# A change to a kernel

A Trainium2 kernel in Tile for eight cores. Each change is traced through the code before it is run; then its result is given, and at the end why.

## The inputs

From the reference program:

~~~python
D_MODEL = 1024
BATCH = 1
SEQ = 512
DEPTH = 2
RET_HEADS = 8
RET_DK = 64
RET_DV = 128
RET_CHUNK = 128
RET_THETA = 10000.0
DSA_HEADS = 8
DSA_DIM = 64
ROT_DIM = DSA_DIM // 4
ROPE_THETA = 500000.0
IDX_HEADS = 4
IDX_DIM = 64
TOPK_MAX = 256
Q_BLOCK = 128
RWKV_HEADS = 8
RWKV_DIM = 64
DECAY_LORA = 64
AAA_LORA = 64
GATE_LORA = 128
RWKV_GN_EPS = 64e-5
D_FF = 2816
RMS_EPS = 1e-6
NEG_INF = -1e30
N_BRANCH = 3
RET_WIDTH = RET_HEADS * RET_DV
DSA_WIDTH = DSA_HEADS * DSA_DIM
RWKV_WIDTH = RWKV_HEADS * RWKV_DIM
RET_SIZES = (RET_HEADS * RET_DK, RET_HEADS * RET_DK, RET_HEADS * RET_DV, RET_HEADS * RET_DV)
DSA_SIZES = (DSA_HEADS * DSA_DIM, DSA_DIM, DSA_DIM, IDX_HEADS * IDX_DIM, IDX_DIM, IDX_HEADS)
RWKV_SIZES = (RWKV_WIDTH, RWKV_WIDTH, RWKV_WIDTH, DECAY_LORA, AAA_LORA, GATE_LORA)
GATE_COLS = N_BRANCH * D_MODEL
GROUP_SIZES = (sum(RET_SIZES), sum(DSA_SIZES), sum(RWKV_SIZES), GATE_COLS)
N_IN = sum(GROUP_SIZES)
~~~

The reference program's inputs, by name, type and shape, before any split over the cores:

~~~text
x: bfloat16 [1, 512, 1024]
norm_ffa: bfloat16 [2, 1024]
ffa_w_in: bfloat16 [2, 1024, 5632]
ffa_w_out: bfloat16 [2, 2816, 1024]
norm_mix: bfloat16 [2, 1024]
w_in: bfloat16 [2, 1024, 8900]
rwkv_mu: bfloat16 [2, 1792]
rwkv_w0: bfloat16 [2, 512]
rwkv_w2: bfloat16 [2, 64, 512]
rwkv_a0: bfloat16 [2, 512]
rwkv_a2: bfloat16 [2, 64, 512]
rwkv_g2: bfloat16 [2, 128, 512]
rwkv_k_k: bfloat16 [2, 512]
rwkv_k_a: bfloat16 [2, 512]
rwkv_r_k: bfloat16 [2, 8, 64]
rwkv_ln_w: bfloat16 [2, 512]
rwkv_ln_b: bfloat16 [2, 512]
p_ret: bfloat16 [2, 1024, 1024]
p_dsa: bfloat16 [2, 512, 1024]
p_rwkv: bfloat16 [2, 512, 1024]
w_out: bfloat16 [2, 1024, 1024]
norm_ffb: bfloat16 [2, 1024]
ffb_w_in: bfloat16 [2, 1024, 5632]
ffb_w_out: bfloat16 [2, 2816, 1024]
norm_final: bfloat16 [1024]
~~~

## The kernel

This version passes the check below. Parts that the changes do not touch are left out, as marked.

~~~python
import numpy as np
import ml_dtypes
import concourse.bass as bass
from concourse import mybir
from concourse.kernels.custom_comms.mesh import tile_mesh_einops_device
BF = mybir.dt.bfloat16
F32 = mybir.dt.float32
AF = mybir.ActivationFunctionType
OP = mybir.AluOpType
AX = mybir.AxisListType
W8 = ("core_a", "core_b", "hbm")
G8 = [list(range(8))]
T, D, L = 512, 1024, 2
FS = 352
HT = 256
EPS = 1e-6
NEG = -1e30
BIG = float(np.float32(ml_dtypes.bfloat16(1e30)))
C_RQ, C_RK, C_RV, C_RG = 0, 64, 128, 256
C_R, C_K, C_WA, C_G, C_V, C_DV = 384, 448, 512, 640, 768, 832
C_DK, C_KI, C_GATE, C_DQ, C_QI, C_W = 896, 960, 1024, 1408, 1920, 2176
NCOL = 2180
# ... lines 23 to 33 left out
def _tables():
    bf = ml_dtypes.bfloat16
    t = {}
    eye = np.eye(128, dtype=np.float32)
# ... lines 38 to 45 left out
    C = np.concatenate([rc.T, rc.T], 0)
    S = np.concatenate([-rs.T, rs.T], 0)
    t["ropeC"] = np.concatenate([C, C * 0.125], 0).astype(bf)
    t["ropeS"] = np.concatenate([S, S * 0.125], 0).astype(bf)
    perm = np.zeros((128, 128), np.float32)
# ... lines 51 to 55 left out
    C = np.ones((64, T))
    S = np.zeros((64, T))
# ... lines 58 to 63 left out
    perm = np.zeros((128, 128), np.float32)
    for m in range(128):
        d = m % 64
        if d < 16:
            perm[m - d + (d + 8) % 16, m] = 1
    t["permD"] = perm.astype(bf)
    own = np.array([[(j // 32) * 256 + 32 * c + j % 32 for j in range(64)] for c in range(8)])
# ... lines 71 to 77 stand in the diff
    t["decay"] = np.stack([np.where(rel >= 0, np.exp(lg[c] * np.maximum(rel, 0)), 0.0) for c in range(8)]).astype(np.float32)
    i = np.arange(128)
    lo = (i[None, :] < i[:, None]).astype(np.float32)
    t["mA"] = lo.astype(bf)
    t["mE"] = np.concatenate([lo.T, (i[:, None] <= i[None, :]).astype(np.float32)], 1).astype(bf)
    lv = []
    for l in range(7):
        b = 1 << l
# ... lines 86 to 92 stand in the diff
    nc = tc.nc
    V, A, PE, P, SP = nc.vector, nc.scalar, nc.tensor, nc.gpsimd, nc.sync
# ... lines 95 to 97 left out
    tabs = {k: nc.inline_tensor(v, name="tb_" + k) for k, v in _tables().items()}
    probe = globals().get("_probe")
# ... lines 100 to 109 left out
    with const as cp, wts as wp, act as ap, one as op_, psA as pa, psB as pb:
        def mmt(shape=(128, 2, HT), dt=F32):
            return pa.tile(list(shape), dt, name="mm", tag="mm")
        def hdt(shape, dt=F32):
            return pb.tile(list(shape), dt, name="hd", tag="hd")
        xin = cp.tile([128, 4, 128], BF, name="xin")
        SP.dma_start(out=xin[:], in_=ins["x"][0, :, :].rearrange("(a p) d -> p a d", p=128))
        ct = {}
# ... lines 118 to 129 left out
        ident = ct["identb"]
        W = {}
# ... lines 132 to 157 left out
            g2 = wp.tile([128, 64], BF, name="g2", tag="g2")
# ... lines 159 to 176 left out
            wm = wp.tile([128, 8, NCOL], BF, name="wm", tag="wm", bufs=1)
# ... lines 178 to 202 left out
            pd = wp.tile([128, 4, 128], BF, name="pd", tag="pd", bufs=1)
# ... lines 204 to 212 left out
        identf = ct["identf"]
        load_ffn(0, "a")
        load_small(1)
# ... lines 216 to 222 stand in the diff
        ctab("cscore", BF, True)
# ... lines 224 to 230 left out
        onesb = cp.tile([128, 1], BF, name="onesb")
# ... lines 232 to 240 left out
        xr = [cp.tile([128, HT], F32, name=f"xr{h}") for h in range(2)]
# ... lines 242 to 252 left out
        def send_a(h, g):
            m = ap.tile([128, HT + 6], BF, name="msg", tag=f"msg{h}")
            P.memset(m[:, 0:2], 0.0)
            sq = ap.tile([128, HT], BF, name="sq", tag=f"sq{h}")
            A.activation(sq[:], xr[h][:], AF.Square)
            A.activation(m[:, 2 : HT + 2], xr[h][:], AF.Copy, scale=g)
            return m, sq
        def send_b(h, msq):
            m, sq = msq
            ps = hdt([128, 2])
            for j in range(2):
                PE.matmul(ps[:, j : j + 1], sq[:, 128 * j : 128 * j + 128], onesb[:], start=True, stop=True)
            V.tensor_copy(m[:, HT + 2 : HT + 4], ps[:])
            V.tensor_tensor(out=m[:, HT + 4 : HT + 6], in0=ps[:], in1=m[:, HT + 2 : HT + 4], op=OP.subtract)
            xg = ap.tile([128, 8, HT + 6], BF, name="xg", tag=f"xg{h}")
            gather(xg[:], m[:], "R p f -> S p R f", f"h{h}")
            return xg
        def send_x(h, g):
            return send_b(h, send_a(h, g))
        def stat_a(xg, h):
            ss = ap.tile([128, 2], F32, name="ss", tag=f"ss{h}")
            V.tensor_reduce(out=ss[:], in_=xg[:, :, HT + 2 : HT + 6].rearrange("p r (q t) -> p t r q", q=2), axis=AX.XY, op=OP.add)
            rt = ap.tile([128, 2], F32, name="rt", tag=f"rt{h}")
            rsq(rt[:], ss[:], 2, 1.0 / D, EPS)
            return rt
        def stat_b(rt, h):
            ps = hdt([128, HT])
            for j in range(2):
                PE.matmul(ps[:, 128 * j : 128 * j + 128], rt[:, j : j + 1].to_broadcast([128, 128]), identf[:], start=True, stop=True)
            rb = ap.tile([128, HT], F32, name="rb", tag=f"rb{h}")
            A.activation(rb[:], ps[:], AF.Copy)
            return rb
        def stat(xg, h):
            return stat_b(stat_a(xg, h), h)
        class Ffn:
            def __init__(self, l, s, h):
                self.wi, self.wo, self.h = W["ffi", l, s], W["ffo", l, s], h
                self.xg, self.acts, self.ps = xs[h], [], {}
# ... lines 291 to 299 left out
                g = ap.tile([128, HT], F32, name="fg", tag="fg", bufs=2)
# ... lines 301 to 303 left out
                u = ap.tile([128, HT], F32, name="fu", tag="fu", bufs=2)
# ... lines 305 to 325 left out
            def sum(self):
                h = self.h
                ps = hdt([128, HT])
                for r in range(8):
                    PE.matmul(ps[:], ident[:], self.rcv[:, r, :], start=(r == 0), stop=(r == 7))
# ... lines 331 to 337 stand in the diff
                    rt0 = stat_a(f0.xg, 0)
# ... lines 339 to 341 left out
                    if pend:
                        pend[0].sum()
                        msq = send_a(1, pend[1])
# ... lines 345 to 369 left out
                    if gn is not None:
                        msq = send_a(0, gn)
                    f1.ev(2)
                    f1.out(0)
                    if gn is not None:
                        xs[0] = send_b(0, msq)
                    for b in range(1, 4):
# ... lines 377 to 386 stand in the diff
            om = op_.tile([128, 14], F32, name="om", tag="om")
            V.tensor_scalar(out=om[:], in0=pf[:], scalar1=-1.0, scalar2=1.0, op0=OP.mult, op1=OP.add)
# ... lines 389 to 391 left out
            V.tensor_scalar(out=ka1[:], in0=pf[:, 10:11], scalar1=-0.5, scalar2=1.0, op0=OP.mult, op1=OP.add)
# ... lines 393 to 404 stand in the diff
                    V.tensor_copy(xo[:, :, 64 * d + 32 * h : 64 * d + 32 * h + 32], xg[:, :, bass.ds(pidv * 32 + 2, 32)])
            def projF(c0, h, prev=0):
                ps = mmt((128, HT + prev))
                for k in range(8):
                    PE.matmul(ps[:], wm[:, k, c0 : c0 + 128], xgs[h][:, k, 2 - prev : HT + 2], start=(k == 0), stop=(k == 7))
                return ps
            kT = op_.tile([65, T], BF, name="kT", tag="kT")
            kiT = op_.tile([128, T], BF, name="kiT", tag="kiT")
# ... lines 413 to 415 left out
            P.memset(kT[64:65, :], 1.0)
# ... lines 417 to 425 stand in the diff
                V.tensor_tensor(out=t1[:], in0=k0[:], in1=C[:, sl(h)], op=OP.mult)
                t2 = ap.tile([128, HT], BF, name="dk2", tag="dk2")
                V.tensor_tensor(out=t2[:], in0=p2[:], in1=S[:, sl(h)], op=OP.mult)
# ... lines 429 to 435 stand in the diff
                return tmp
            def shift_b(dst, ps, tmp, mucol, a, b):
                V.scalar_tensor_tensor(out=dst, in0=ps[a:b, 0:HT], scalar=pf[a:b, mucol : mucol + 1], in1=tmp[a:b, :], op0=OP.mult, op1=OP.add)
# ... lines 439 to 446 left out
            eL = op_.tile([64, T], F32, name="eL", tag="eL")
# ... lines 448 to 452 left out
            WU = op_.tile([128, 4, 128], BF, name="WU", tag="WU")
            QcT = op_.tile([64, 4, 64], F32, name="QcT", tag="QcT")
            Nc = op_.tile([64, 4, 64], F32, name="Nc", tag="Nc")
            Rt = op_.tile([64, T], BF, name="Rt", tag="Rt")
            yw = [None, None]
            def rwkv_a(h):
                s = sl(h)
                ps = projF(C_WA, h, 1)
                wa = ap.tile([128, HT], BF, name="wa", tag="wa")
# ... lines 462 to 473 stand in the diff
                kn = ap.tile([128, 2], F32, name="kn", tag="kn")
# ... lines 475 to 480 left out
                tw = ap.tile([64, HT], F32, name="tw", tag="tw")
                A.activation(tw[:], pl[:], AF.Tanh, bias=hf[0:64, 7:8], scale=0.5)
                ta = ap.tile([64, HT], F32, name="ta", tag="ta")
# ... lines 484 to 490 stand in the diff
                enL = ap.tile([64, HT], F32, name="enL", tag="enL")
                A.activation(enL[:], Lc[:], AF.Exp, scale=-1.0)
# ... lines 493 to 498 stand in the diff
                kk = ap.tile([64, HT], F32, name="kk", tag="kk")
# ... lines 500 to 502 left out
                kh = ap.tile([64, HT], F32, name="kh", tag="kh")
# ... lines 504 to 511 left out
            def rwkv_v(h):
                s = sl(h)
                ps = projF(C_V, h, 1)
# ... lines 515 to 520 stand in the diff
                A.activation(vT[:, 2 * h : 2 * h + 2, :], pt2[:, :, 0:64], AF.Copy)
                A.activation(vd[:, 2 * h : 2 * h + 2, 0:64], pt2[:, :, 64:128], AF.Copy)
            def rwkv_g(h):
                s = sl(h)
                ps = projF(C_G, h, 1)
                gl = ap.tile([128, HT], BF, name="gl", tag="gl")
                tmp = shift_a(ps, 5, 128)
# ... lines 528 to 533 stand in the diff
                pbn = hdt([64, HT])
                PE.matmul(pbn[:], rkm[:], rk_[:, s], start=True, stop=True)
                V.tensor_tensor(out=bon[:, s], in0=pbn[:], in1=vv[0:64, s], op=OP.mult)
# ... lines 537 to 539 left out
            def rwkv_b1(h):
                cs_ = (2 * h, 2 * h + 1)
                p1 = hdt([128, 2, 256])
# ... lines 543 to 549 left out
                mE = ct["mE"][:].unsqueeze(1).to_broadcast([128, 2, 256])
                V.tensor_tensor(out=e1, in0=p1[:], in1=mE, op=OP.mult)
                X = ap.tile([128, 2, 2, 128], BF, name="X", tag=f"X{h}", bufs=2)
                V.tensor_tensor(out=X[:, 0, :, :], in0=p3[:], in1=ct["mL0"][:].unsqueeze(1).to_broadcast([128, 2, 128]), op=OP.mult)
                P.tensor_tensor(out=X[:, 0, :, :], in0=X[:, 0, :, :], in1=idb, op=OP.add)
# ... lines 555 to 564 stand in the diff
                for j, c in enumerate(cs_):
                    ar = AR[:, c, :, :].rearrange("p a t -> p (a t)")
# ... lines 567 to 572 stand in the diff
                    PE.transpose(pt[:, j, 1, :], Kh[:, ch(c)], ident[0:64, 0:64])
                    PE.transpose(pt[:, j, 2, :], AR[:, c, 0, :], ident[0:64, 0:64])
# ... lines 575 to 580 left out
            def inv_p(h, lv):
                X, AT = Xs[h], ATs[h]
                pp1 = hdt([128, 2, 128])
                for j in range(2):
                    PE.matmul(pp1[:, j, :], AT[:, lv, j, :], X[:, 0, j, :], start=True, stop=True)
                P1 = ap.tile([128, 2, 128], BF, name="P1", tag=f"P1{h}", bufs=2)
                A.activation(P1[:], pp1[:], AF.Copy)
                return P1
# ... lines 589 to 602 stand in the diff
                X = Xs[h]
# ... lines 604 to 610 stand in the diff
                    PE.matmul(pq[:, 1, j, :], BKT[:, c, 0, :], WU[:, c, 64:128], start=True, stop=False)
                    PE.matmul(pq[:, 1, j, :], BKT[:, c, 1, :], vT[:, c, :], start=False, stop=True)
                V.tensor_tensor(out=QcT[:, 2 * h : 2 * h + 2, :], in0=pq[:, 0, :, :], in1=identf[0:64, 0:64].unsqueeze(1).to_broadcast([64, 2, 64]), op=OP.add)
                for j, c in enumerate(cs_):
                    A.activation(Nc[:, c, :], pq[:, 1, j, :], AF.Copy, scale=eL[:, 128 * c + 127 : 128 * c + 128])
                prt = hdt([64, 2, 128])
# ... lines 617 to 635 stand in the diff
                for j, c in enumerate((2 * h, 2 * h + 1)):
# ... lines 637 to 639 left out
                    if c > 0:
# ... lines 641 to 658 stand in the diff
                V.tensor_tensor(out=yc[:], in0=yc[:], in1=pk[:], op=OP.mult)
                V.scalar_tensor_tensor(out=yc[:], in0=yc[:], scalar=pf[0:64, 13:14], in1=bon[:, s], op0=OP.add, op1=OP.add)
# ... lines 661 to 665 left out
            qr = op_.tile([64, T], BF, name="qr", tag="qr")
            kr = op_.tile([64, T], BF, name="kr", tag="kr")
            vr = op_.tile([128, 4, 128], BF, name="vr", tag="vr")
# ... lines 669 to 712 stand in the diff
            gth = op_.tile([128, 3, T], BF, name="gth", tag="gth")
            def gates(h):
# ... lines 715 to 725 stand in the diff
                for k in range(8):
# ... lines 727 to 732 stand in the diff
                A.activation(QP[:, :, 0, :], psq[0:64, 0:256].rearrange("p (j d) -> p j d", d=64), AF.Copy)
                A.activation(QA[:, 8:12, :], psq[0:64, 256:512].rearrange("p (j d) -> p j d", d=64), AF.Copy)
# ... lines 735 to 746 left out
# ... lines 747 to 752 stand in the diff
                for j in range(4):
                    PE.transpose(pst[0:64, 4 + j, :], QA[:, 8 + j, :], ident[0:64, 0:64])
                qiT = op_.tile([128, 4, 64], BF, name="qiT", tag="qiT")
# ... lines 756 to 761 stand in the diff
                            PE.matmul(ps[64 * kh : 64 * kh + 64, q, :], qiT[64:128, 2 * hp + q, :], kiT[64:128, HT * kh : HT * kh + HT], start=True, stop=True)
                    rl = ap.tile([128, 2, HT], F32, name="rl", tag="rl")
                    A.activation(rl[:], ps[:], AF.Relu)
# ... lines 765 to 814 stand in the diff
                        PE.matmul(pav[:, a, :], pT[:, c, 128 * a : 128 * a + 128], vd[:, c, :], start=(c == 0), stop=(c == 3))
                rec = op_.tile([128, 4, 1], F32, name="rec", tag="rec")
# ... lines 817 to 822 stand in the diff
                ydm = op_.tile([128, 4, 2, 32], BF, name="ydm", tag="ydm")
                V.tensor_copy(ydm[0:64, :, :, :].rearrange("p a h t -> p a (h t)"), pyt[:, :, 0:64])
# ... lines 825 to 885 stand in the diff
            V.tensor_copy(gv[:], W["pv", l][:, 0:3])
            gvs.append(gv)
# ... lines 888 to 902 stand in the diff
            A.activation(xb[:], xr[h][:], AF.Copy, scale=gff[:])
# ... lines 904 to 914 left out
            fg = ap.tile([128, 8, 2, 130], BF, name="xg", tag=f"xg{h}")
# ... lines 916 to 929 left out
~~~

## The check

Each version is built for the chip and then run in the instruction-level simulator with its race detector on. The run must end, and the outputs must be finite and agree with the reference within bounds. A version can fail by a data race, a semaphore race, a deadlock, NaN or inf, wrong values, a read of memory that it has not written, or a refusal by the build. The simulator fills memory that was never written with NaN and refuses most reads of bytes that still belong to an earlier tile. Tile gives a tile its slot at its first write; tiles of one tag take their slots in the order in which the code first writes them, while other ready work may be reordered; a deadlock over slots is found when the kernel is built.

## Change 1, to the kernel above

~~~diff
--- before.py
+++ after.py
@@ -71,7 +71,8 @@
     own2 = np.concatenate([own, own], 1)
     t["ownCS"] = np.stack([np.concatenate([dc[own2[c]], ds_[own2[c]]], 1) for c in range(8)]).astype(np.float32)
     cb = np.where(np.arange(T)[None, None, :] <= own[:, :, None], 0.0, NEG)
-    t["cbias"] = np.where(cb == 0, NEG, 2 * NEG).astype(bf)
+    cbi = np.where(cb == 0, NEG, 2 * NEG)
+    t["cbias"] = np.concatenate([cbi[:, :, :256], cbi[:, :, 256:]], 1).astype(bf)
     t["cscore"] = np.concatenate([cb[:, :, :256], cb[:, :, 256:]], 1).astype(bf)
     lg = np.log1p(-(2.0 ** (-5.0 - np.arange(8))))
     rel = np.arange(T)[None, :] - np.arange(128)[:, None]
@@ -86,7 +87,8 @@
         lv.append(((i[:, None] // (2 * b) == i[None, :] // (2 * b)) & ((i[:, None] // b) % 2 == 1) & ((i[None, :] // b) % 2 == 0)).astype(np.float32))
     t["mL0"] = lv[0].astype(bf)
     t["mLT"] = np.concatenate([m.T for m in lv], 1).astype(bf)
-    t["i64r"] = np.tile(np.eye(64), (1, 8)).astype(bf)
+    e8 = np.tile(np.eye(64), (1, 8))
+    t["i64z"] = np.concatenate([np.concatenate([e8, 0 * e8], 0), np.concatenate([0 * e8, e8], 0)], 1).astype(bf)
     t["cent"] = (np.eye(64) - 1.0 / 64).astype(bf)
     return t
 def kernel(tc, ins, outs):
@@ -216,7 +218,7 @@
         gfin = cp.tile([128, 1], BF, name="gfin")
         SP.dma_start(out=gfin[:], in_=ins["norm_final"][:].unsqueeze(1))
         load_vecs(0)
-        for k in ("dsaC", "dsaS", "permD", "mA", "mE", "mL0", "mLT", "i64r", "cent", "ropeC", "ropeS", "permR"):
+        for k in ("dsaC", "dsaS", "permD", "mA", "mE", "mL0", "mLT", "i64z", "cent", "ropeC", "ropeS", "permR"):
             ctab(k)
         ctab("ownCS", F32, True)
         ctab("cbias", BF, True)
@@ -331,7 +333,7 @@
                 V.scalar_tensor_tensor(out=xr[h][:], in0=ps[:], scalar=0.25, in1=xr[h][:], op0=OP.mult, op1=OP.add)
         ET = mybir.EngineType
         def ffns(stages):
-            with tc.manual_schedule(engines={ET.PE, ET.DVE, ET.Activation}):
+            if True:
                 pend = None
                 for l, s, gn in stages:
                     f0 = Ffn(l, s, 0)
@@ -377,10 +379,16 @@
                         f1.out(b)
                     f1.a2a()
                     pend = (f1, gn)
-                pend[0].sum()
-                if pend[1] is not None:
-                    xs[1] = send_b(1, send_a(1, pend[1]))
-        def mixer(l, xgs, nxt):
+                p_, hold = pend, []
+                def t0():
+                    p_[0].sum()
+                    if p_[1] is not None:
+                        hold.append(send_a(1, p_[1]))
+                def t1():
+                    xs[1] = send_b(1, hold[0])
+                return t0, t1
+        def mixer(l, tail, g2):
+            xgs = [xs[0], None]
             wm = W["wm", l]
             pf = op_.tile([128, 14], F32, name="pf", tag="pf")
             V.tensor_copy(pf[:], W["pv", l][:])
@@ -393,12 +401,13 @@
             rkm = op_.tile([64, 64], BF, name="rkm", tag="rkm")
             V.tensor_copy(rkm[:], pf[0:64, 11:12].to_broadcast([64, 64]))
             xo = op_.tile([128, 8, 128], BF, name="xo", tag="xo")
-            for h in range(2):
+            def norm(h, rb):
                 xg = xgs[h]
-                rb = stat(xg, h)
                 for k in (0, 4):
-                    xs = xg[:, k : k + 4, 2 : HT + 2]
-                    V.tensor_tensor(out=xs, in0=xs, in1=rb[:].unsqueeze(1).to_broadcast([128, 4, HT]), op=OP.mult)
+                    x_ = xg[:, k : k + 4, 2 : HT + 2]
+                    V.tensor_tensor(out=x_, in0=x_, in1=rb[:].unsqueeze(1).to_broadcast([128, 4, HT]), op=OP.mult)
+            def own(h):
+                xg = xgs[h]
                 if h:
                     P.tensor_copy(xg[:, :, 1:2], xgs[0][:, :, HT + 1 : HT + 2])
                 for d in range(2):
@@ -417,9 +426,11 @@
             P.memset(vd[:, :, 64:65], 1.0)
             def sl(h):
                 return slice(HT * h, HT * h + HT)
-            def rope(ps, h, perm, C, S, o0, o1):
-                k0 = ap.tile([128, HT], BF, name="dk0", tag="dk0")
+            def rope(c0, h, perm, C, S, o0, o1):
+                ps = projF(c0, h)
+                k0 = ap.tile([128, HT], BF, name="dk0", tag="dk0", bufs=2)
                 A.activation(k0[:], ps[:], AF.Copy)
+                yield
                 p2 = hdt([128, HT])
                 PE.matmul(p2[:], perm[:], k0[:], start=True, stop=True)
                 t1 = ap.tile([128, HT], BF, name="dk1", tag="dk1")
@@ -429,7 +440,7 @@
                 V.tensor_tensor(out=o0, in0=t1[0:64, :], in1=t2[0:64, :], op=OP.add)
                 V.tensor_tensor(out=o1, in0=t1[64:128, :], in1=t2[64:128, :], op=OP.add)
             def dsa_k(h):
-                rope(projF(C_DK, h), h, ct["permD"], ct["dsaC"], ct["dsaS"], kT[0:64, sl(h)], kiT[64:128, sl(h)])
+                return rope(C_DK, h, ct["permD"], ct["dsaC"], ct["dsaS"], kT[0:64, sl(h)], kiT[64:128, sl(h)])
             def shift_a(ps, mucol, n):
                 tmp = ap.tile([128, HT], F32, name="tsm", tag="tsm", bufs=2)
                 A.activation(tmp[0:n, :], ps[0:n, 1 : HT + 1], AF.Copy, scale=om[0:n, mucol : mucol + 1])
@@ -462,12 +473,14 @@
                 tmp = shift_a(ps, 4, 128)
                 shift_b(wa[:], ps, tmp, 4, 0, 128)
                 A.activation(wa[0:64, :], wa[0:64, :], AF.Tanh)
+                yield
                 ps = projF(C_R, h, 1)
                 tmp = shift_a(ps, 3, 128)
                 shift_b(kS[:, s], ps, tmp, 3, 64, 128)
                 shift_b(rS[:, s], ps, tmp, 3, 0, 64)
                 ksq = ap.tile([64, HT], BF, name="ksq", tag="ksq")
                 A.activation(ksq[:], kS[:, s], AF.Square, scale=pf[0:64, 9:10])
+                yield
                 pn = hdt([128, 2])
                 for j in range(2):
                     PE.matmul(pn[:, j : j + 1], ksq[:, 128 * j : 128 * j + 128], onesb[0:64, :], start=True, stop=True)
@@ -484,7 +497,7 @@
                 A.activation(ta[:], pl2[:], AF.Tanh, bias=hf[0:64, 8:9], scale=0.5)
                 lw = ap.tile([64, HT], F32, name="lw", tag="lw")
                 c0 = -0.5 * float(np.exp(-0.5))
-                V.tensor_scalar(out=lw[:], in0=tw[:], scalar1=c0, scalar2=c0, op0=OP.mult, op1=OP.add)
+                P.tensor_scalar(out=lw[:], in0=tw[:], scalar1=c0, scalar2=c0, op0=OP.mult, op1=OP.add)
                 Lc = ap.tile([64, HT], F32, name="Lc", tag="Lc")
                 V.tensor_tensor_scan(out=Lc[:], data0=scanm[:], data1=lw[:], initial=0.0, op0=OP.mult, op1=OP.add)
                 P.tensor_tensor(out=lw[:], in0=Lc[:], in1=lw[:], op=OP.subtract)
@@ -493,6 +506,7 @@
                 A.activation(eL[:, s], Lc[:], AF.Exp)
                 eLp = ap.tile([64, HT], F32, name="eLp", tag="eLp")
                 A.activation(eLp[:], lw[:], AF.Exp)
+                yield
                 pk = hdt([64, HT])
                 for j in range(2):
                     PE.matmul(pk[:, 128 * j : 128 * j + 128], kn[:, j : j + 1].to_broadcast([128, 64]), identf[:], start=True, stop=True)
@@ -515,6 +529,7 @@
                 tmp = shift_a(ps, 6, 64)
                 shift_b(vv[0:64, s], ps, tmp, 6, 0, 64)
                 A.activation(vv[64:128, s], ps[64:128, 1 : HT + 1], AF.Copy)
+                yield
                 pt2 = hdt([128, 2, 128], BF)
                 for j in range(2):
                     PE.transpose(pt2[:, j, :], vv[:, HT * h + 128 * j : HT * h + 128 * j + 128], ident[:])
@@ -528,6 +543,7 @@
                 shift_b(gl[:], ps, tmp, 5, 0, 128)
                 A.activation(gl[:], gl[:], AF.Tanh, scale=0.5)
                 P.tensor_scalar(out=sgl[:, s], in0=gl[:], scalar1=0.5, scalar2=0.5, op0=OP.mult, op1=OP.add)
+                yield
                 pg = hdt([64, HT])
                 PE.matmul(pg[:], W["g2", l][:], sgl[:, s], start=True, stop=True)
                 A.activation(gR[:, s], pg[:], AF.Copy)
@@ -555,10 +571,16 @@
                 AT = ap.tile([128, 7, 2, 128], BF, name="ATl", tag="snd", bufs=2)
                 at = E1[:, 2 * h : 2 * h + 2, 0, :]
                 for lv in range(7):
-                    eng = V if lv < 3 else P
+                    eng = V if lv < 2 else P
                     eng.tensor_tensor(out=AT[:, lv, :, :], in0=at, in1=ct["mLT"][:, 128 * lv : 128 * lv + 128].unsqueeze(1).to_broadcast([128, 2, 128]), op=OP.mult)
                 V.tensor_tensor(out=X[:, 1, :, :], in0=AT[:, 0, :, :], in1=idb, op=OP.add)
                 Xs[h], ATs[h] = X, AT
+                yield
+                for lv in range(1, 7):
+                    P1 = inv_p(h, lv)
+                    yield
+                    inv_x(h, lv, P1)
+                    yield
             def rwkv_b2(h):
                 cs_ = (2 * h, 2 * h + 1)
                 p2 = hdt([128, 2, 256])
@@ -567,6 +589,7 @@
                     PE.matmul(p2[:, j, :], Kh[:, ch(c)], ar, start=True, stop=True)
                 e2 = E2[:, 2 * h : 2 * h + 2, :, :].rearrange("p c a t -> p c (a t)")
                 V.tensor_tensor(out=e2, in0=p2[:], in1=ct["mE"][:].unsqueeze(1).to_broadcast([128, 2, 256]), op=OP.mult)
+                yield
                 pt = hdt([128, 2, 4, 64], BF)
                 for j, c in enumerate(cs_):
                     PE.transpose(pt[:, j, 0, :], Bh[:, ch(c)], ident[0:64, 0:64])
@@ -589,14 +612,16 @@
             def inv_x(h, lv, P1):
                 X = Xs[h]
                 Xn = ap.tile([128, 2, 2, 128], BF, name="X", tag=f"X{h}", bufs=2)
-                pd_ = hdt([128, 2, 2, 128])
                 if lv < 6:
+                    p0 = hdt([128, 2, 128])
+                    PE.matmul(p0[:], ident[:], X[:, 0, :, :], start=True, stop=False)
                     for j in range(2):
-                        PE.matmul(pd_[:, 0, j, :], X[:, 1, j, :], P1[:, j, :], start=True, stop=True)
+                        PE.matmul(p0[:, j, :], X[:, 1, j, :], P1[:, j, :], start=False, stop=(j == 1))
+                    A.activation(Xn[:, 0, :, :], p0[:], AF.Copy)
+                p1 = hdt([128, 2, 128])
                 for j in range(2):
-                    PE.matmul(pd_[:, 1, j, :], P1[:, j, :], X[:, 1, j, :], start=True, stop=True)
-                a = 0 if lv < 6 else 1
-                V.tensor_tensor(out=Xn[:, a:2, :, :], in0=pd_[:, a:2, :, :], in1=X[:, a:2, :, :], op=OP.add)
+                    PE.matmul(p1[:, j, :], P1[:, j, :], X[:, 1, j, :], start=True, stop=True)
+                V.tensor_tensor(out=Xn[:, 1, :, :], in0=p1[:], in1=X[:, 1, :, :], op=OP.add)
                 Xs[h] = Xn
             def rwkv_c(h):
                 cs_ = (2 * h, 2 * h + 1)
@@ -604,7 +629,8 @@
                 pwu = hdt([128, 2, 128])
                 for j, c in enumerate(cs_):
                     PE.matmul(pwu[:, j, :], X[:, 1, j, :], WUr[:, c, :], start=True, stop=True)
-                V.tensor_copy(WU[:, 2 * h : 2 * h + 2, :], pwu[:])
+                A.activation(WU[:, 2 * h : 2 * h + 2, :], pwu[:], AF.Copy)
+                yield
                 pq = hdt([64, 2, 2, 64])
                 for j, c in enumerate(cs_):
                     PE.matmul(pq[:, 0, j, :], WU[:, c, 0:64], BKT[:, c, 0, :], start=True, stop=True)
@@ -617,19 +643,25 @@
                 for j, c in enumerate(cs_):
                     PE.matmul(prt[:, j, :], WU[:, c, 0:64], E1[:, c, 1, :], start=True, stop=True)
                 V.tensor_tensor(out=Rt[:, sl(h)].rearrange("p (c t) -> p c t", c=2), in0=prt[:], in1=AR[:, 2 * h : 2 * h + 2, 1, :], op=OP.add)
+                yield
+                for c in (0, 1) if h == 0 else (2,):
+                    rwkv_s(c)
+                    yield
+                yield from rwkv_y(h)
             Sb4 = [None] * 4
-            def rwkv_s():
-                S = Nc[:, 0, :]
-                for c in range(3):
-                    if c > 0:
-                        p_s = hdt([64, 64])
-                        PE.matmul(p_s[:], QcT[:, c, :], S, start=True, stop=True)
-                        Sn = ap.tile([64, 64], F32, name="Sn", tag="Sn", bufs=2)
-                        V.scalar_tensor_tensor(out=Sn[:], in0=p_s[:], scalar=eL[:, 128 * c + 127 : 128 * c + 128], in1=Nc[:, c, :], op0=OP.mult, op1=OP.add)
-                        S = Sn[:]
-                    Sb = ap.tile([64, 64], BF, name="Sb", tag="Sb", bufs=3)
-                    A.activation(Sb[:], S, AF.Copy)
-                    Sb4[c + 1] = Sb
+            St = [None]
+            def rwkv_s(c):
+                if c == 0:
+                    St[0] = Nc[:, 0, :]
+                else:
+                    p_s = hdt([64, 64])
+                    PE.matmul(p_s[:], QcT[:, c, :], St[0], start=True, stop=True)
+                    Sn = ap.tile([64, 64], F32, name="Sn", tag="Sn", bufs=2)
+                    V.scalar_tensor_tensor(out=Sn[:], in0=p_s[:], scalar=eL[:, 128 * c + 127 : 128 * c + 128], in1=Nc[:, c, :], op0=OP.mult, op1=OP.add)
+                    St[0] = Sn[:]
+                Sb = ap.tile([64, 64], BF, name="Sb", tag="Sb", bufs=3)
+                A.activation(Sb[:], St[0], AF.Copy)
+                Sb4[c + 1] = Sb
             def rwkv_y(h):
                 s = sl(h)
                 py = hdt([64, HT])
@@ -641,18 +673,21 @@
                         PE.matmul(o, Sb4[c][:], Rt[:, ch(c)], start=False, stop=True)
                 yb = ap.tile([64, HT], BF, name="yb", tag="yb")
                 A.activation(yb[:], py[:], AF.Copy)
+                yield
                 pc = hdt([64, HT])
                 PE.matmul(pc[:], ct["cent"][:], yb[:], start=True, stop=True)
                 ysq = ap.tile([64, HT], BF, name="ysq", tag="ysq")
                 A.activation(ysq[:], pc[:], AF.Square)
                 yc = ap.tile([64, HT], F32, name="yc", tag="kk")
                 V.tensor_scalar(out=yc[:], in0=pc[:], scalar1=pf[0:64, 12:13], scalar2=None, op0=OP.mult)
+                yield
                 pn = hdt([128, 2])
                 for j in range(2):
                     PE.matmul(pn[:, j : j + 1], ysq[:, 128 * j : 128 * j + 128], onesb[0:64, :], start=True, stop=True)
                 yn = ap.tile([128, 2], F32, name="yn", tag="yn")
                 V.tensor_copy(yn[:], pn[:])
                 rsq(yn[:], yn[:], 2, 1.0 / 64, 64e-5)
+                yield
                 pk = hdt([64, HT])
                 for j in range(2):
                     PE.matmul(pk[:, 128 * j : 128 * j + 128], yn[:, j : j + 1].to_broadcast([128, 64]), identf[:], start=True, stop=True)
@@ -669,44 +704,55 @@
             yr = [None, None]
             sgs = [None, None]
             def ret_a(h):
-                rope(projF(C_RQ, h), h, ct["permR"], ct["ropeC"], ct["ropeS"], qr[:, sl(h)], kr[:, sl(h)])
-                ps = mmt((128, 2, 128))
-                for j in range(2):
-                    for k in range(8):
-                        PE.matmul(ps[:, j, :], xgs[h][:, k, 2 + 128 * j : 130 + 128 * j], wm[:, k, C_RV : C_RV + 128], start=(k == 0), stop=(k == 7))
-                A.activation(vr[:, 2 * h : 2 * h + 2, :], ps[:], AF.Copy)
                 ps = projF(C_RG, h)
                 th_ = ap.tile([128, HT], F32, name="fth", tag="fth", bufs=2)
                 A.activation(th_[:], ps[:], AF.Tanh, scale=0.5)
                 sg = ap.tile([128, HT], F32, name="sg", tag=f"sg{h}")
                 V.scalar_tensor_tensor(out=sg[:], in0=th_[:], scalar=1.0, in1=ps[:], op0=OP.add, op1=OP.mult)
                 sgs[h] = sg
+                yield
+                yield from rope(C_RQ, h, ct["permR"], ct["ropeC"], ct["ropeS"], qr[:, sl(h)], kr[:, sl(h)])
+                yield
+                ps = mmt((128, 2, 128))
+                for j in range(2):
+                    for k in range(8):
+                        PE.matmul(ps[:, j, :], xgs[h][:, k, 2 + 128 * j : 130 + 128 * j], wm[:, k, C_RV : C_RV + 128], start=(k == 0), stop=(k == 7))
+                A.activation(vr[:, 2 * h : 2 * h + 2, :], ps[:], AF.Copy)
             def ret_b(h):
                 sg = sgs[h]
                 po = mmt((128, HT))
                 nb = 2 * h + 2
+                ems = []
                 for b in range(nb):
                     i0 = max(128 * b, HT * h)
                     n = HT * h + HT - i0
                     pss = hdt([128, HT])
                     PE.matmul(pss[:, 0:n], kr[:, 128 * b : 128 * b + 128], qr[:, i0 : i0 + n], start=True, stop=True)
-                    em = ap.tile([128, HT], BF, name="em", tag="em", bufs=2)
+                    em = ap.tile([128, HT], BF, name="em", tag="em", bufs=3)
                     V.tensor_tensor(out=em[:, 0:n], in0=pss[:, 0:n], in1=ct["decay"][:, i0 - 128 * b : i0 - 128 * b + n], op=OP.mult)
-                    PE.matmul(po[:, HT - n : HT], vr[:, b, :], em[:, 0:n], start=(b == 0), stop=(b == nb - 1))
+                    ems.append((em, n))
+                    if b % 2:
+                        yield
+                        for q in (b - 1, b):
+                            em, n = ems[q]
+                            PE.matmul(po[:, HT - n : HT], vr[:, q, :], em[:, 0:n], start=(q == 0), stop=(q == nb - 1))
                 osq = ap.tile([128, HT], BF, name="osq", tag="osq")
                 A.activation(osq[:], po[:], AF.Square)
+                V.scalar_tensor_tensor(out=sg[:], in0=sg[:], scalar=0.5, in1=po[:], op0=OP.mult, op1=OP.mult)
+                yield
                 pn = hdt([128, 2])
                 for j in range(2):
                     PE.matmul(pn[:, j : j + 1], osq[:, 128 * j : 128 * j + 128], onesb[:], start=True, stop=True)
                 on = ap.tile([128, 2], F32, name="on", tag="on")
                 V.tensor_copy(on[:], pn[:])
                 rsq(on[:], on[:], 2, 1.0 / 128, EPS)
-                V.scalar_tensor_tensor(out=sg[:], in0=sg[:], scalar=0.5, in1=po[:], op0=OP.mult, op1=OP.mult)
+                yield
                 pk = hdt([128, HT])
                 for j in range(2):
                     PE.matmul(pk[:, 128 * j : 128 * j + 128], on[:, j : j + 1].to_broadcast([128, 128]), identf[:], start=True, stop=True)
                 ym = ap.tile([128, HT], BF, name="yrm", tag=f"yrm{h}")
                 V.tensor_tensor(out=ym[:], in0=sg[:], in1=pk[:], op=OP.mult)
+                yield
                 yg = ap.tile([128, 8, HT], BF, name="ygr", tag="snd", bufs=2)
                 gather(yg[:], ym[:], "R p f -> S p R f", f"r{h}")
                 yr[h] = yg
@@ -715,11 +761,12 @@
                 for b in range(3):
                     ps = projF(C_GATE + 128 * b, h)
                     A.activation(gth[:, b, sl(h)], ps[:], AF.Tanh, scale=0.5)
+                    yield
             qT = op_.tile([65, T], BF, name="qT", tag="qT")
             sc = op_.tile([128, HT], F32, name="sc", tag="sc")
-            scf = op_.tile([64, 512], F32, name="scf", tag="scf")
+            scw = op_.tile([128, HT], F32, name="scw", tag="scw")
             srt = op_.tile([128, 128], F32, name="srt", tag="srt")
-            mb = op_.tile([64, 512], BF, name="mb", tag="mb")
+            mb = op_.tile([128, HT], BF, name="mb", tag="mb")
             def dsa_q():
                 psq = mmt((128, 512))
                 psi = mmt((128, 260))
@@ -727,6 +774,7 @@
                     PE.matmul(psi[:], xo[:, k, :], wm[:, k, C_QI : C_QI + 260], start=(k == 0), stop=(k == 7))
                 for k in range(8):
                     PE.matmul(psq[:], xo[:, k, :], wm[:, k, C_DQ : C_DQ + 512], start=(k == 0), stop=(k == 7))
+                yield
                 QA = op_.tile([64, 12, 64], BF, name="QA", tag="QA")
                 QP = QA[:, 0:8, :].rearrange("p (j two) d -> p j two d", two=2)
                 A.activation(QP[:, :, 1, :], psi[0:64, 0:256].rearrange("p (j d) -> p j d", d=64), AF.Copy)
@@ -747,6 +795,7 @@
                 V.tensor_tensor(out=r4[:], in0=QA[:, :, 8:16], in1=cob, op=OP.mult)
                 V.tensor_tensor(out=QA[:, :, 0:8], in0=r1[:], in1=r2[:], op=OP.subtract)
                 V.tensor_tensor(out=QA[:, :, 8:16], in0=r3[:], in1=r4[:], op=OP.add)
+                yield
                 pst = hdt([128, 8, 64], BF)
                 for j in range(4):
                     PE.transpose(pst[:, j, :], QA[:, 2 * j : 2 * j + 2, :].rearrange("p a d -> p (a d)"), ident[0:64, 0:64])
@@ -756,6 +805,7 @@
                 A.activation(qiT[64:128, :, :], pst[64:128, 0:4, :], AF.Copy)
                 A.activation(qT[0:64, :], pst[0:64, :, :].rearrange("p a b -> p (a b)"), AF.Copy)
                 for hp in range(2):
+                    yield
                     ps = hdt([128, 2, HT])
                     for q in range(2):
                         for kh in range(2):
@@ -765,50 +815,65 @@
                     for q in range(2):
                         hh = 2 * hp + q
                         V.scalar_tensor_tensor(out=sc[:], in0=rl[:, q, :], scalar=wo_[:, hh : hh + 1], in1=(ct["cscore"][:] if hh == 0 else sc[:]), op0=OP.mult, op1=OP.add)
-                P.tensor_copy(scf[:, 0:HT], sc[0:64, :])
-                P.tensor_copy(scf[:, HT:512], sc[64:128, :])
             def topk():
                 for r in range(16):
-                    V.max(out=srt[:, 8 * r : 8 * r + 8], in_=sc[:])
+                    src = sc if r == 0 else scw
+                    V.max(out=srt[:, 8 * r : 8 * r + 8], in_=src[:])
                     if r < 15:
-                        V.match_replace(out=sc[:], in_to_replace=srt[:, 8 * r : 8 * r + 8], in_values=sc[:], imm_value=-3e30)
-                sr2 = op_.tile([64, 128], F32, name="sr2", tag="sr2")
-                V.tensor_copy(sr2[:], srt[64:128, :])
-                mm_ = op_.tile([64, 128], F32, name="mm_", tag="mm_")
-                V.tensor_tensor(out=mm_[:], in0=srt[0:64, :], in1=sr2[:, ::-1], op=OP.max)
-                th = op_.tile([64, 1], F32, name="th", tag="th")
+                        V.match_replace(out=scw[:], in_to_replace=srt[:, 8 * r : 8 * r + 8], in_values=src[:], imm_value=-3e30)
+                    yield
+                srs = op_.tile([128, 128], F32, name="srs", tag="srs")
+                A.activation(srs[0:64, :], srt[64:128, :], AF.Copy)
+                V.tensor_copy(srs[64:128, :], srt[0:64, :])
+                yield
+                mm_ = op_.tile([128, 128], F32, name="mm_", tag="mm_")
+                V.tensor_tensor(out=mm_[:], in0=srt[:], in1=srs[:, ::-1], op=OP.max)
+                th = op_.tile([128, 1], F32, name="th", tag="th")
                 V.tensor_reduce(out=th[:], in_=mm_[:], axis=AX.X, op=OP.min)
-                eq = op_.tile([64, 512], BF, name="eq", tag="eq")
-                V.tensor_scalar(out=eq[:], in0=scf[:], scalar1=th[:], scalar2=None, op0=OP.is_equal)
-                cum = op_.tile([64, 512], BF, name="cum", tag="cum")
-                V.tensor_tensor_scan(out=cum[:], data0=onesb[0:64, 0:1].to_broadcast([64, 512]), data1=eq[:], initial=0.0, op0=OP.mult, op1=OP.add)
-                gt = op_.tile([64, 512], BF, name="gt", tag="gt")
-                cnt = op_.tile([64, 1], F32, name="cnt", tag="cnt")
-                V.tensor_scalar(out=gt[:], in0=scf[:], scalar1=th[:], scalar2=0.0, op0=OP.is_gt, op1=OP.add, accum_out=cnt[:])
-                need = op_.tile([64, 1], F32, name="need", tag="need")
+                gt = op_.tile([128, HT], BF, name="gt", tag="gt")
+                cnt = op_.tile([128, 1], F32, name="cnt", tag="cnt")
+                V.tensor_scalar(out=gt[:], in0=sc[:], scalar1=th[:], scalar2=0.0, op0=OP.is_gt, op1=OP.add, accum_out=cnt[:])
+                eq = op_.tile([128, HT], BF, name="eq", tag="eq")
+                V.tensor_scalar(out=eq[:], in0=sc[:], scalar1=th[:], scalar2=None, op0=OP.is_equal)
+                sw = op_.tile([128, 2], F32, name="sw", tag="sw")
+                P.memset(sw[:, 1:2], 0.0)
+                V.tensor_copy(sw[0:64, 0:1], cnt[64:128, :])
+                V.tensor_copy(sw[64:128, 0:1], cnt[0:64, :])
+                cum = op_.tile([128, HT], BF, name="cum", tag="cum")
+                V.tensor_tensor_scan(out=cum[:], data0=onesb[:, 0:1].to_broadcast([128, HT]), data1=eq[:], initial=0.0, op0=OP.mult, op1=OP.add)
+                V.tensor_copy(sw[64:128, 1:2], cum[0:64, HT - 1 : HT])
+                need = op_.tile([128, 1], F32, name="need", tag="need")
                 V.tensor_scalar(out=need[:], in0=cnt[:], scalar1=-1.0, scalar2=128.0, op0=OP.mult, op1=OP.add)
+                V.tensor_tensor(out=need[:], in0=need[:], in1=sw[:, 0:1], op=OP.subtract)
+                V.tensor_tensor(out=need[:], in0=need[:], in1=sw[:, 1:2], op=OP.subtract)
                 V.scalar_tensor_tensor(out=eq[:], in0=cum[:], scalar=need[:], in1=eq[:], op0=OP.is_le, op1=OP.mult)
                 V.tensor_tensor(out=gt[:], in0=gt[:], in1=eq[:], op=OP.add)
                 V.scalar_tensor_tensor(out=mb[:], in0=gt[:], scalar=BIG, in1=ct["cbias"][:], op0=OP.mult, op1=OP.add)
+            ydgs = [None]
             def attend():
                 mx = op_.tile([128, 4], F32, name="mx", tag="mx")
                 for a in range(4):
                     ps = hdt([128, 512])
                     PE.matmul(ps[:], qT[0:64, 128 * a : 128 * a + 128], kT[0:64, :], start=True, stop=False)
-                    PE.matmul(ps[:], ct["i64r"][:, 0:128], mb[:], start=False, stop=True)
+                    for kh in range(2):
+                        PE.matmul(ps[:, HT * kh : HT * kh + HT], ct["i64z"][:, 512 * kh : 512 * kh + 128], mb[:], start=False, stop=(kh == 1))
                     V.reduce_max(out=mx[:, a : a + 1], in_=ps[:], axis=AX.X)
+                    yield
                 nmx = op_.tile([128, 4], BF, name="nmx", tag="nmx")
                 V.tensor_scalar(out=nmx[:], in0=mx[:], scalar1=-1.0, scalar2=None, op0=OP.mult)
+                yield
                 pmx = hdt([1, 512])
                 for a in range(4):
                     PE.matmul(pmx[:, 128 * a : 128 * a + 128], nmx[:, a : a + 1], ident[:], start=True, stop=True)
                 A.activation(qT[64:65, :], pmx[:], AF.Copy)
                 pT = ap.tile([128, 4, 512], BF, name="pT", tag="xg0")
                 for c in range(4):
+                    yield
                     ps = hdt([128, 512])
-                    PE.matmul(ps[:], mb[:, 128 * c : 128 * c + 128], ct["i64r"][:], start=True, stop=False)
+                    PE.matmul(ps[:], mb[:, 128 * (c % 2) : 128 * (c % 2) + 128], ct["i64z"][:, 512 * (c // 2) : 512 * (c // 2) + 512], start=True, stop=False)
                     PE.matmul(ps[:], kT[:, 128 * c : 128 * c + 128], qT[:], start=False, stop=True)
                     A.activation(pT[:, c, :], ps[:], AF.Exp, scale=0.125)
+                yield
                 pav = hdt([128, 4, 65])
                 for a in range(4):
                     for c in range(4):
@@ -817,6 +882,7 @@
                 V.reciprocal(rec[:], pav[:, :, 64:65])
                 yd = op_.tile([128, 4, 64], BF, name="yd", tag="yd")
                 V.tensor_tensor(out=yd[:], in0=pav[:, :, 0:64], in1=rec[:].to_broadcast([128, 4, 64]), op=OP.mult)
+                yield
                 pyt = hdt([64, 4, 128], BF)
                 for a in range(4):
                     PE.transpose(pyt[:, a, :], yd[:, a, :], ident[:])
@@ -825,61 +891,92 @@
                 A.activation(ydm[64:128, :, :, :].rearrange("p a h t -> p a (h t)"), pyt[:, :, 64:128], AF.Copy)
                 ydg = ap.tile([128, 8, 4, 2, 32], BF, name="ydg", tag="xg1")
                 gather(ydg[:].rearrange("p r a h t -> p r (a h t)"), ydm[:].rearrange("p a h t -> p (a h t)"), "R p f -> S p R f", "d")
-                return ydg
-            dsa_k(0)
-            rwkv_a(0)
-            dsa_k(1)
-            dsa_q()
-            rwkv_a(1)
-            topk()
-            for h in range(2):
-                rwkv_b1(h)
-            for h in range(2):
-                rwkv_v(h)
-            for h in range(2):
-                rwkv_b2(h)
-            fill = [lambda: ret_a(0), lambda: ret_a(1), lambda: rwkv_g(0), lambda: rwkv_g(1), lambda: gates(0), lambda: gates(1)]
-            for lv in range(1, 7):
-                P1s = [inv_p(h, lv) for h in range(2)]
-                for h in range(2):
-                    inv_x(h, lv, P1s[h])
-                fill[lv - 1]()
-            for h in range(2):
-                rwkv_c(h)
-            rwkv_s()
-            for h in range(2):
-                rwkv_y(h)
-            for h in range(2):
-                ret_b(h)
-            ydg = attend()
-            if probe:
-                probe(tc, l, dict(locals(), xr=xr))
-            for h in range(2):
-                mg = ap.tile([128, HT], F32, name="mg", tag="tw")
+                ydgs[0] = ydg
+            mgs, mgbs = [None, None], [None, None]
+            def mrg_r(h):
+                mg = ap.tile([128, HT], F32, name="mg", tag=f"sg{h}")
                 ps = mmt((128, HT))
                 for r in range(8):
                     PE.matmul(ps[:], W["pr", l][:, r, :], yr[h][:, r, :], start=(r == 0), stop=(r == 7))
                 V.scalar_tensor_tensor(out=mg[:], in0=gth[:, 0, sl(h)], scalar=1.0, in1=ps[:], op0=OP.add, op1=OP.mult)
+                mgs[h] = mg
+                yield
+            def mrg_d(h):
+                ps = mmt((128, HT))
+                for a in range(4):
+                    PE.matmul(ps[:].rearrange("p (r t) -> p r t", r=8), W["pd", l][:, a, :], ydgs[0][:, :, a, h, :], start=(a == 0), stop=(a == 3))
+                m3 = ap.tile([128, HT], F32, name="m3", tag="fu", bufs=2)
+                V.scalar_tensor_tensor(out=m3[:], in0=gth[:, 1, sl(h)], scalar=1.0, in1=ps[:], op0=OP.add, op1=OP.mult)
+                V.tensor_tensor(out=mgs[h][:], in0=mgs[h][:], in1=m3[:], op=OP.add)
+                yield
+            def mrg_w(h):
                 ps = mmt((128, HT))
                 for r in range(8):
                     PE.matmul(ps[:], W["pw", l][:, r, :], yw[h][:, r, :], start=(r == 0), stop=(r == 7))
-                m2 = ap.tile([128, HT], F32, name="m2", tag="ta")
+                m2 = ap.tile([128, HT], F32, name="m2", tag="fg", bufs=2)
                 V.scalar_tensor_tensor(out=m2[:], in0=gth[:, 2, sl(h)], scalar=1.0, in1=ps[:], op0=OP.add, op1=OP.mult)
-                P.tensor_tensor(out=mg[:], in0=mg[:], in1=m2[:], op=OP.add)
-                ps = mmt((128, HT))
-                for a in range(4):
-                    PE.matmul(ps[:].rearrange("p (r t) -> p r t", r=8), W["pd", l][:, a, :], ydg[:, :, a, h, :], start=(a == 0), stop=(a == 3))
-                m3 = ap.tile([128, HT], F32, name="m3", tag="lw")
-                V.scalar_tensor_tensor(out=m3[:], in0=gth[:, 1, sl(h)], scalar=1.0, in1=ps[:], op0=OP.add, op1=OP.mult)
                 mm2 = ap.tile([128, HT], BF, name="mgb", tag=f"mgb{h}")
-                V.tensor_tensor(out=mm2[:], in0=mg[:], in1=m3[:], op=OP.add)
+                V.tensor_tensor(out=mm2[:], in0=mgs[h][:], in1=m2[:], op=OP.add)
                 mgg = ap.tile([128, 8, HT], BF, name="rcv", tag="rcv", bufs=2)
                 gather(mgg[:], mm2[:], "R p f -> S p R f", f"h{h}")
+                yield
                 ps = hdt([128, HT])
                 for r in range(8):
                     PE.matmul(ps[:], W["wo", l][:, r, :], mgg[:, r, :], start=(r == 0), stop=(r == 7))
                 V.scalar_tensor_tensor(out=xr[h][:], in0=ps[:], scalar=0.5, in1=xr[h][:], op0=OP.mult, op1=OP.add)
-                nxt(h)
+                msq = send_a(h, g2)
+                yield
+                xs[h] = send_b(h, msq)
+            def fin(g):
+                for _ in g:
+                    pass
+            def mixrun(seq):
+                for g in seq:
+                    if next(g, None) is None:
+                        pass
+            rt0 = stat_a(xgs[0], 0)
+            rb0 = stat_b(rt0, 0)
+            tail[0]()
+            norm(0, rb0)
+            own(0)
+            dk0, dk1, a0, a1, v0, v1 = dsa_k(0), dsa_k(1), rwkv_a(0), rwkv_a(1), rwkv_v(0), rwkv_v(1)
+            i0, i1, b0, b1 = rwkv_b1(0), rwkv_b1(1), rwkv_b2(0), rwkv_b2(1)
+            c0, c1, gg0, gg1 = rwkv_c(0), rwkv_c(1), rwkv_g(0), rwkv_g(1)
+            ra0, ra1, rb_0, rb_1 = ret_a(0), ret_a(1), ret_b(0), ret_b(1)
+            q, t, at = dsa_q(), topk(), attend()
+            ga0, ga1 = gates(0), gates(1)
+            mixrun([a0, dk0])
+            tail[1]()
+            xgs[1] = xs[1]
+            mixrun([a0, dk0, v0, a0, ra0, v0, a0, ra0])
+            fin(a0)
+            rt1 = stat_a(xgs[1], 1)
+            mixrun([i0, ra0])
+            rb1 = stat_b(rt1, 1)
+            norm(1, rb1)
+            own(1)
+            mixrun([dk1, i0, q, dk1, i0, q, b0, i0, a1, q, i0, b0, q, i0, a1, q, i0])
+            mixrun([v1, t, i0, a1, t, t, i0, ra1, t, a1, t, t, i0, v1, t, i0, ra1, t, t, i0])
+            mixrun([i0, i1, b1, t, t, ra1, c0, i1, b1, ra1, t, t, i1, c0, gg0, t, t, i1, c0, t, t, ga0, i1, gg0, c0, t])
+            mixrun([i1, t, c0, rb_0, i1, ga0, at, c0, i1, rb_0, at, c0, i1, ga0, at, rb_0, i1, at, c0, gg1, at, rb_0, i1, ga0, at, i1, rb_0, at, gg1, i1, at, ga1, i1, at, i1])
+            fin(c0)
+            fin(rb_0)
+            mixrun([at, c1, at, ga1, c1, rb_1, at, ga1, c1, rb_1])
+            fin(at)
+            mixrun([c1, rb_1, c1, rb_1, rb_1, c1, rb_1])
+            mr0, md0, mw0 = mrg_r(0), mrg_d(0), mrg_w(0)
+            fin(i1)
+            fin(gg1)
+            mr1, md1, mw1 = mrg_r(1), mrg_d(1), mrg_w(1)
+            mixrun([mr0, c1, md0, mw0, c1])
+            fin(rb_1)
+            fin(c1)
+            mixrun([mr1, md1, mw0, mw1])
+            fin(mw0)
+            fin(mw1)
+            if probe:
+                ydg = ydgs[0]
+                probe(tc, l, dict(locals(), xr=xr))
         gvs = []
         for l in range(L):
             gv = cp.tile([128, 3], F32, name=f"gv{l}")
@@ -888,15 +985,13 @@
         xs = [None, None]
         for h in range(2):
             xs[h] = send_x(h, gvs[0][:, 0:1])
-        def sender(g):
-            def f(h):
-                xs[h] = send_x(h, g)
-            return f
-        ffns([(0, "a", gvs[0][:, 1:2])])
-        mixer(0, list(xs), sender(gvs[0][:, 2:3]))
-        ffns([(0, "b", gvs[1][:, 0:1]), (1, "a", gvs[1][:, 1:2])])
-        mixer(1, list(xs), sender(gvs[1][:, 2:3]))
-        ffns([(1, "b", None)])
+        with tc.manual_schedule(engines={ET.PE, ET.DVE, ET.Activation}):
+            tl = ffns([(0, "a", gvs[0][:, 1:2])])
+            mixer(0, tl, gvs[0][:, 2:3])
+            tl = ffns([(0, "b", gvs[1][:, 0:1]), (1, "a", gvs[1][:, 1:2])])
+            mixer(1, tl, gvs[1][:, 2:3])
+            tl = ffns([(1, "b", None)])
+            tl[0]()
         for h in range(2):
             m = ap.tile([128, 2, 128 + 2], BF, name="fmsg", tag="fmsg")
             xb = ap.tile([128, HT], BF, name="xb", tag="xb")
~~~

### Trace

1. Hunks in order.
- Tables: `cbias` becomes 128 rows by 256. `i64r` becomes `i64z`, 128 by 1024.
- `ffns`: the manual schedule moves outside. The last `sum`/`send` becomes the closures `t0`, `t1`.
- `mixer`: `norm`/`own` split, `xgs[1]` filled late.
- `rope`, `rwkv_a`, `rwkv_v`, `rwkv_g`, `rwkv_b1`, `rwkv_b2`, `rwkv_c`, `rwkv_y`, `ret_a`, `ret_b`, `gates`, `dsa_q`, `topk`, `attend` become generators. `dk0` gets 2 slots, `em` 3.
- `inv_x`: the identity add moves to PE in `p0`, with separate `hd` tiles `p0`, `p1`.
- `rwkv_s(c)` runs one chunk per call, with state in `St`.
- `topk`: 128-partition form with `scw`, `srs`, `sw`.
- `attend`: mask matmuls with `i64z`; the result goes to `ydgs`.
- Merge: `mrg_r`, `mrg_d`, `mrg_w`; `mg` takes tag `sg{h}`, `m2` `fg`, `m3` `fu`.
- Driver: `mixrun` lists and `fin`.

2. Mask. `mb` row p<64 holds keys 0..255, row p>=64 keys 256..511. For kh=0, `i64z[:, 0:128]` has eye rows on top and zeros below, so columns 0..255 get the upper rows. For kh=1, the slice at 512 selects the lower rows. In the transposed form c//2 picks the half and c%2 the 128 columns. Both agree with `cbi`. The zeros multiply finite values of about 1e30, so they give 0.

3. `inv_x`. The matmul with `start=True` covers all 256 columns of `p0`, clearing the bank's bits and setting those of the 256 columns. The two `start=False` matmuls then add on columns whose bits are set, as the Trainium skill's PSUM page describes for accumulation groups. X[0] + X[1]ᵀ·P1 is the old sum. `p1` is a separate tile and feeds only the X[1] half.

4. `topk`. Round 0 reads `sc` and writes `scw`; later rounds work in `scw`, so `sc` stays whole for `is_gt`. `srs` has both halves written before `mm_`. In `sw`, column 1 is zeroed over all rows, then its lower half is overwritten with the count from `cum[0:64, HT-1]`; column 0 is written in two halves. Every byte read has a writer. GpSimd touches only SBUF here.

5. Does each generator receive enough `next` calls? `mixrun` advances each entry by one segment and leaves the rest suspended, so the lists have to be counted.
- `rwkv_b1`: 1 + 12 yields, and its work is done at the 13th call. `i0` gets 1 + 6 + 5 + 1 = 13, just before `c0` reads `Xs[0]`. `i1` is closed by `fin(i1)`.
- `dsa_q`: 4 yields, 5 calls needed; `q` appears 5 times.
- `topk`: 17 yields, 18 needed. `t` gets 9, then 9, so `mb` exists before the first `at`. The extra `t` does nothing.
- `rwkv_a`: 3 yields, 4 needed. `a0` gets 1 + 3, and `a1` gets 2 + 2.
- `v0`, `v1`, `b0`, `b1`, `dk0`, `dk1`, `gg0`: 2 needed, 2 given.
- `gates`: the third call does the last block. `ga0` gets 4, `ga1` 3.

6. `ret_a` next. Its first segment ends at the `yield` after `sgs[h] = sg`. `yield from rope(...)` adds the one yield inside `rope`, after `k0`. The third yield stands after `rope` returns. The fourth segment holds the V projection, `A.activation(vr[:, 2 * h : 2 * h + 2, :], ps[:], AF.Copy)`. Four calls are needed. `ra1` gets two in the list starting `[v1, t, ...` and two in `[i0, i1, b1, t, t, ra1, c0, i1, b1, ra1, ...`, which makes four.

7. `ra0` appears twice in `mixrun([a0, dk0, v0, a0, ra0, v0, a0, ra0])` and once in `mixrun([i0, ra0])`. That is three. Does a later list or a `fin` complete it? The `fin` calls name `a0`, `c0`, `rb_0`, `at`, `i1`, `gg1`, `rb_1`, `c1`, `mw0`, `mw1`. No `fin(ra0)` stands there, and no later list contains `ra0`. The generator stays suspended at its third yield, and the write of `vr[:, 0:2, :]` is never emitted.

8. Who else writes `vr`? It is created by `vr = op_.tile([128, 4, 128], BF, ...)`, and the lines from there to `ret_a` and beyond are printed. The left-out lines 661 to 665 stand before its creation. `ra1` writes only `vr[:, 2:4, :]`. Nothing fills blocks 0 and 1.

9. Who reads them? `rb_0` has nb=2. Its first call writes `em` for b=0 and b=1. Its second call issues `PE.matmul(po[:, HT - n : HT], vr[:, q, :], em[:, 0:n], ...)` for q=0 and q=1. Both read 128 × 128 bf16 blocks that nothing has written in layer 0. `rb_1` does the same for q=0 and q=1 of its four blocks. No schedule alters this, since no such write instruction exists.

10. Remaining places. `c0` needs 8 calls and gets `fin(c0)`; `Sb4[1]`, `Sb4[2]` come from its s(0), s(1), and s(2) in `c1` comes before its `rwkv_y(1)`. In `ret_b`, `em` has at most two live tiles. `pT` takes tag `xg0` at its first write, in the 7th `at` call, after `ga0`'s third call, so no PE reader of `xg0` follows it.

11. `ydg` takes tag `xg1` in the 12th `at` call, while `ga1`'s third segment, which reads `xgs[1]`, comes next in the code. Could that be a slot cycle? The gather would wait for that PE read, but PE reaches the read before `mrg_d`, the first consumer of `ydg`. Nothing printed makes `ga1` wait for the gather. `ygr` on `snd` waits likewise for `AT`, and `fin(i1)` comes before any reader of `yr`. The slot count of the `mm` pool is in unseen lines; `psi` and `psq` are held across one yield, with only `dk1`'s second segment and an `i0` segment between, and neither takes `mm`.

12. Ranking. The missing fourth `ra0` step is certain and is met in layer 0, at the second segment of `rb_0`. The operand bytes were never written, so the simulator holds NaN there. NaN spreading through `po` and on to the output would be the consequence; the unwritten read comes first. Forecast: the version fails by a read of never-written memory in `vr[:, 0:2, :]`, with NaN as the other face of the same fault.

Verdict before the run: it reads memory that it has not written, or goes out of bounds (chance of passing: 4 in 100).

### Result

The version read memory that it had not written, or went out of bounds.

~~~text
concourse.bass_interp.WorkerFailure: Worker process crashed during simulation: 1 (exit code 1), 2 (exit code 1), 3 (exit code 1), 4 (exit code 1), 5 (exit code 1), 6 (exit code 1), 7 (exit code 1), 8 (exit code 1)
Worker 1 raised RuntimeError: Attempt to read data for sbuf tensor vr_667 (id: 132) accessed memory that's uninitialized
(The other workers' errors are in this exception's `raised`, and on stderr.)
~~~

## Trying a fix

Step 7 found this fault, with steps 8 and 9 for its extent: vr_667 in the message is the tile `vr`, whose blocks 0 and 1 lack a writer because `ra0` stops one call short. A repair can supply that fourth call before the second `rb_0`; recounting the other lists shows no shortfall.

~~~diff
--- before.py
+++ after.py
@@ -952,5 +952,5 @@
             fin(a0)
             rt1 = stat_a(xgs[1], 1)
-            mixrun([i0, ra0])
+            mixrun([i0, ra0, ra0])
             rb1 = stat_b(rt1, 1)
             norm(1, rb1)
~~~

The fourth call emits the V projection for half 0 and the copy into `vr[:, 0:2, :]`, after `norm(0, rb0)` and long before `rb_0` or `pT` takes `xg0`. It adds one `mm` tile that is read at once, at a point where no other `mm` tile is held across a yield, so a slot cycle is unlikely. What remains is a second fault hidden so far, for instance the late `ga1` read of `xg1` or a wrong value in `topk`. Chance of passing: 86 in 100.

The patched version passed the check.

The pass confirms that one more `ra0` step supplies the missing blocks, and that no further fault shows in the check; the patched version was not run on a chip. The patch cures the fault: it adds the missing instructions. It gives up nothing of the change. It leaves `mixrun` as it is, which accepts a generator left suspended without complaint, so the counts must still be kept right by hand.

## Why change 1 failed

The rule comes from the code: Python emits only the instructions of the segments that are stepped, and a generator left suspended raises nothing. Before the change `ret_a` was a plain function, called as `lambda: ret_a(0)` from `fill`, so one call emitted the V projection and its copy whole, ahead of `ret_b(h)`.

A chip would be harmed too (not run): the program holds no write of those blocks, so both retention halves would multiply whatever bytes SBUF held.

The trace in hindsight. The forecast was right. Steps 6 and 7 decided it, four steps needed against 2 + 1 = 3 given; steps 8 and 9 tied that to the unwritten blocks.

Step 5 is false in one place: "`i1` is closed by `fin(i1)`". `c1` first reads `Xs[1]` well before that line. What closes it is the count: `i1` gets 5 + 10 = 15 steps in the two lists before the first `c1`, and 13 do all its work.

The other counts hold on recount. Step 11 left the slot count of `mm` open because it stands in unseen lines. The failing run got past the build, where a deadlock over slots would have been found, and the patched version keeps the same `psi`, `psq` code and passes.

To carry over. When straight-line emission is turned into generators stepped from hand-written lists, count each generator's yields, including those inside `yield from`, against its entries before the first consumer of its last segment, and check each earlier segment against its own first consumer in the same way; a `fin` placed after the consumer does not help.
